# Slot assignment for the second-half modulation weights and the transpose PSUM tag in the layer-0 startup

A Trainium2 kernel in Tile, reviewed for correctness before it was run.

## The reference

~~~python
import math
import jax, jax.numpy as jnp
from jax import lax
import numpy as np
D_MODEL = 1024
BATCH = 1
SEQ = 512
DEPTH = 2
CTX_LEN = 256
GRID_W = 64
HEAD_DIM = 64
N_Q_HEADS = 8
N_KV_HEADS = 2
Q_PER_KV = N_Q_HEADS // N_KV_HEADS
ATTN_WIDTH = N_Q_HEADS * HEAD_DIM
KV_WIDTH = N_KV_HEADS * HEAD_DIM
WINDOW = 128
Q_BLOCK = 128
ROPE_BASE = 10000.0
ROPE_PAIRS_PER_AXIS = HEAD_DIM // 4
CONV_WIDTH = 256
CONV_K = 3
SSM_WIDTH = 256
SSM_GROUP = 16
SSM_GROUPS = SSM_WIDTH // SSM_GROUP
SSM_STATE = 64
MIX_WIDTH = ATTN_WIDTH + CONV_WIDTH + SSM_WIDTH
IN_WIDTH = ATTN_WIDTH + 2 * KV_WIDTH + 3 * CONV_WIDTH + SSM_WIDTH
D_FF = 4 * D_MODEL
N_MOD = 6
EPS = 1e-6
NEG_INF = -1e30
kernel_name = 'hybrid_dit_parallel_groups'
def rms_norm(t, g):
    tf = t.astype(jnp.float32)
    y = tf * lax.rsqrt(jnp.mean(tf * tf, axis=-1, keepdims=True) + EPS)
    return y.astype(t.dtype) * g
def modulate(t, shift, scale):
    return t * (1 + scale) + shift
def split_in_proj(p):
    sizes = [ATTN_WIDTH, KV_WIDTH, KV_WIDTH, CONV_WIDTH, CONV_WIDTH, CONV_WIDTH]
    return jnp.split(p, list(np.cumsum(sizes)), axis=-1)
def axial_rope_tables(n_tokens):
    rows = n_tokens // GRID_W
    row = jnp.broadcast_to(jnp.arange(rows)[:, None], (rows, GRID_W)).reshape(-1)
    col = jnp.broadcast_to(jnp.arange(GRID_W)[None, :], (rows, GRID_W)).reshape(-1)
    freqs = ROPE_BASE ** (-jnp.arange(ROPE_PAIRS_PER_AXIS, dtype=jnp.float32) / ROPE_PAIRS_PER_AXIS)
    ang = jnp.concatenate([row[:, None].astype(jnp.float32) * freqs,
                           col[:, None].astype(jnp.float32) * freqs], axis=-1)
    return jnp.cos(ang), jnp.sin(ang)
def _rotate(t, c, s):
    t1, t2 = jnp.split(t, 2, axis=-1)
    return jnp.concatenate([t1 * c - t2 * s, t1 * s + t2 * c], axis=-1)
def apply_axial_rope(t, cos, sin):
    c = cos[:, None, :].astype(t.dtype)
    s = sin[:, None, :].astype(t.dtype)
    n = ROPE_PAIRS_PER_AXIS
    half = HEAD_DIM // 2
    return jnp.concatenate([_rotate(t[..., :half], c[..., :n], s[..., :n]),
                            _rotate(t[..., half:], c[..., n:], s[..., n:])], axis=-1)
def windowed_latent_attention(q, k, v, kc, vc, sink):
    bsz, n_lat = q.shape[0], q.shape[1]
    n_ctx = kc.shape[1]
    n_blocks = n_lat // Q_BLOCK
    span = Q_BLOCK + 2 * WINDOW
    scale = HEAD_DIM ** -0.5
    pad = ((0, 0), (WINDOW, WINDOW), (0, 0), (0, 0))
    kp = jnp.pad(k, pad)
    vp = jnp.pad(v, pad)
    s_ctx_all = None
    def block(i):
        start = i * Q_BLOCK
        qb = lax.dynamic_slice_in_dim(q, start, Q_BLOCK, axis=1)
        kb = lax.dynamic_slice_in_dim(kp, start, span, axis=1)
        vb = lax.dynamic_slice_in_dim(vp, start, span, axis=1)
        qpos = start + jnp.arange(Q_BLOCK)
        kpos = start - WINDOW + jnp.arange(span)
        mask = (jnp.abs(qpos[:, None] - kpos[None, :]) <= WINDOW) & (kpos >= 0) & (kpos < n_lat)
        s_lat = jnp.einsum('bqhgd,bkhd->bhgqk', qb, kb).astype(jnp.float32) * scale
        s_lat = jnp.where(mask, s_lat, NEG_INF)
        s_ctx = jnp.einsum('bqhgd,bkhd->bhgqk', qb, kc).astype(jnp.float32) * scale
        s_sink = jnp.broadcast_to(sink.astype(jnp.float32)[None, :, :, None, None],
                                  s_ctx.shape[:-1] + (1,))
        p = jax.nn.softmax(jnp.concatenate([s_lat, s_ctx, s_sink], axis=-1), axis=-1)
        p_lat = p[..., :span].astype(v.dtype)
        p_ctx = p[..., span:span + n_ctx].astype(v.dtype)
        return (jnp.einsum('bhgqk,bkhd->bqhgd', p_lat, vb)
                + jnp.einsum('bhgqk,bkhd->bqhgd', p_ctx, vc))
    o = lax.map(block, jnp.arange(n_blocks))
    return jnp.moveaxis(o, 0, 1).reshape(bsz, n_lat, ATTN_WIDTH)
def context_attention(qc, kc, vc, sink):
    bsz, n_ctx = qc.shape[0], qc.shape[1]
    s = jnp.einsum('bqhgd,bkhd->bhgqk', qc, kc).astype(jnp.float32) * (HEAD_DIM ** -0.5)
    s_sink = jnp.broadcast_to(sink.astype(jnp.float32)[None, :, :, None, None], s.shape[:-1] + (1,))
    p = jax.nn.softmax(jnp.concatenate([s, s_sink], axis=-1), axis=-1)[..., :n_ctx]
    o = jnp.einsum('bhgqk,bkhd->bqhgd', p.astype(vc.dtype), vc)
    return o.reshape(bsz, n_ctx, ATTN_WIDTH)
def centred_conv3(z, w):
    zp = jnp.pad(z, ((0, 0), (1, 1), (0, 0)))
    return zp[:, :-2] * w[0] + zp[:, 1:-1] * w[1] + zp[:, 2:] * w[2]
def diag_scan(lam_bar, drive, h0, reverse):
    if h0 is not None:
        edge = -1 if reverse else 0
        drive = drive.at[:, edge].add(lam_bar * h0)
    decay = jnp.broadcast_to(lam_bar, (1, drive.shape[1]) + lam_bar.shape)
    def combine(left, right):
        a_l, b_l = left
        a_r, b_r = right
        return a_l * a_r, a_r * b_l + b_r
    _, h = lax.associative_scan(combine, (decay, drive), reverse=reverse, axis=1)
    return h
def s5_bidirectional(u, uc, lam_re, lam_im, log_dt, b_re, b_im, c_re, c_im, d_skip, w_glu, b_glu,
                     with_ctx_out):
    f32 = jnp.float32
    lam = lax.complex(lam_re.astype(f32), lam_im.astype(f32))
    dt = jnp.exp(log_dt.astype(f32))[..., None]
    lam_bar = jnp.exp(lam * dt)
    b_bar = ((lam_bar - 1) / lam)[..., None] * lax.complex(b_re.astype(f32), b_im.astype(f32))
    c_mat = lax.complex(c_re.astype(f32), c_im.astype(f32))
    def drive(t, direction):
        tg = t.astype(f32).reshape(t.shape[0], t.shape[1], SSM_GROUPS, SSM_GROUP).astype(jnp.complex64)
        return jnp.einsum('blgi,gpi->blgp', tg, b_bar[direction])
    h_ctx_f = diag_scan(lam_bar[0], drive(uc, 0), None, False)
    h_ctx_b = diag_scan(lam_bar[1], drive(uc, 1), None, True)
    h_lat_f = diag_scan(lam_bar[0], drive(u, 0), h_ctx_f[:, -1], False)
    h_lat_b = diag_scan(lam_bar[1], drive(u, 1), h_ctx_b[:, 0], True)
    def readout(t, hf, hb):
        y = jnp.real(jnp.einsum('blgp,gip->blgi', hf, c_mat[0])
                     + jnp.einsum('blgp,gip->blgi', hb, c_mat[1])).reshape(t.shape)
        y = (y + d_skip.astype(f32) * t.astype(f32)).astype(t.dtype)
        g = jax.nn.gelu(y)
        return g * jax.nn.sigmoid(g @ w_glu + b_glu)
    out_ctx = readout(uc, h_ctx_f, h_ctx_b) if with_ctx_out else None
    return readout(u, h_lat_f, h_lat_b), out_ctx
def hybrid_mixer(h_lat, h_ctx, w_in, conv_w, sink, lam_re, lam_im, log_dt, b_re, b_im, c_re, c_im,
                 d_skip, w_glu, b_glu, w_out, cos, sin, with_ctx_out):
    bsz, n_lat, _ = h_lat.shape
    n_ctx = h_ctx.shape[1]
    q, k, v, cb, cc, cx, u = split_in_proj(h_lat @ w_in)
    qc, kc, vc, cbc, ccc, cxc, uc = split_in_proj(h_ctx @ w_in)
    sink = sink.reshape(N_KV_HEADS, Q_PER_KV)
    q = apply_axial_rope(q.reshape(bsz, n_lat, N_Q_HEADS, HEAD_DIM), cos, sin)
    q = q.reshape(bsz, n_lat, N_KV_HEADS, Q_PER_KV, HEAD_DIM)
    k = apply_axial_rope(k.reshape(bsz, n_lat, N_KV_HEADS, HEAD_DIM), cos, sin)
    v = v.reshape(bsz, n_lat, N_KV_HEADS, HEAD_DIM)
    kc = kc.reshape(bsz, n_ctx, N_KV_HEADS, HEAD_DIM)
    vc = vc.reshape(bsz, n_ctx, N_KV_HEADS, HEAD_DIM)
    attn = windowed_latent_attention(q, k, v, kc, vc, sink)
    conv = cb * centred_conv3(cc * cx, conv_w)
    ssm, ssm_c = s5_bidirectional(u, uc, lam_re, lam_im, log_dt, b_re, b_im, c_re, c_im, d_skip,
                                  w_glu, b_glu, with_ctx_out)
    out_lat = jnp.concatenate([attn, conv, ssm], axis=-1) @ w_out
    if not with_ctx_out:
        return out_lat, None
    qc = qc.reshape(bsz, n_ctx, N_KV_HEADS, Q_PER_KV, HEAD_DIM)
    attn_c = context_attention(qc, kc, vc, sink)
    conv_c = cbc * centred_conv3(ccc * cxc, conv_w)
    out_ctx = jnp.concatenate([attn_c, conv_c, ssm_c], axis=-1) @ w_out
    return out_lat, out_ctx
def squared_relu_mlp(t, w1, w2):
    return jnp.square(jax.nn.relu(t @ w1)) @ w2
def setup_inputs(seed: int = 0) -> dict:
    key = jax.random.key(seed)
    ks = jax.random.split(key, 24)
    f32 = jnp.float32
    nrm = lambda k, shape, s: jax.random.normal(k, shape, f32) * s
    lam_im_base = jnp.pi * jnp.arange(SSM_STATE, dtype=f32)
    return {
        'x': nrm(ks[0], (BATCH, SEQ, D_MODEL), 1.0),
        'c': nrm(ks[1], (BATCH, D_MODEL), 1.0),
        'ctx': nrm(ks[2], (BATCH, CTX_LEN, D_MODEL), 1.0),
        'c_ctx': nrm(ks[3], (D_MODEL,), 1.0),
        'w_ada': nrm(ks[4], (DEPTH, D_MODEL, N_MOD * D_MODEL), 0.5 * D_MODEL ** -0.5),
        'b_ada': nrm(ks[5], (DEPTH, N_MOD * D_MODEL), 0.02),
        'norm_g': 1.0 + nrm(ks[6], (DEPTH, 4, D_MODEL), 0.02),
        'w_in': nrm(ks[7], (DEPTH, D_MODEL, IN_WIDTH), D_MODEL ** -0.5),
        'conv_w': nrm(ks[8], (DEPTH, CONV_K, CONV_WIDTH), CONV_K ** -0.5),
        'attn_sink': nrm(ks[9], (DEPTH, N_Q_HEADS), 0.5),
        'ssm_lam_re': -0.5 + nrm(ks[10], (DEPTH, 2, SSM_GROUPS, SSM_STATE), 0.01),
        'ssm_lam_im': lam_im_base + nrm(ks[11], (DEPTH, 2, SSM_GROUPS, SSM_STATE), 0.01),
        'ssm_log_dt': jax.random.uniform(ks[12], (DEPTH, 2, SSM_GROUPS), f32,
                                         minval=math.log(1e-3), maxval=math.log(1e-1)),
        'ssm_b_re': nrm(ks[13], (DEPTH, 2, SSM_GROUPS, SSM_STATE, SSM_GROUP), (2 * SSM_GROUP) ** -0.5),
        'ssm_b_im': nrm(ks[14], (DEPTH, 2, SSM_GROUPS, SSM_STATE, SSM_GROUP), (2 * SSM_GROUP) ** -0.5),
        'ssm_c_re': nrm(ks[15], (DEPTH, 2, SSM_GROUPS, SSM_GROUP, SSM_STATE), (2 * SSM_STATE) ** -0.5),
        'ssm_c_im': nrm(ks[16], (DEPTH, 2, SSM_GROUPS, SSM_GROUP, SSM_STATE), (2 * SSM_STATE) ** -0.5),
        'ssm_d': nrm(ks[17], (DEPTH, SSM_WIDTH), 1.0),
        'w_glu': nrm(ks[18], (DEPTH, SSM_WIDTH, SSM_WIDTH), SSM_WIDTH ** -0.5),
        'b_glu': nrm(ks[19], (DEPTH, SSM_WIDTH), 0.02),
        'w_out': nrm(ks[20], (DEPTH, MIX_WIDTH, D_MODEL), MIX_WIDTH ** -0.5),
        'w_mlp_in': nrm(ks[21], (DEPTH, D_MODEL, D_FF), D_MODEL ** -0.5),
        'w_mlp_out': nrm(ks[22], (DEPTH, D_FF, D_MODEL), D_FF ** -0.5),
    }
def reference(x, c, ctx, c_ctx, w_ada, b_ada, norm_g, w_in, conv_w, attn_sink, ssm_lam_re, ssm_lam_im,
              ssm_log_dt, ssm_b_re, ssm_b_im, ssm_c_re, ssm_c_im, ssm_d, w_glu, b_glu, w_out,
              w_mlp_in, w_mlp_out):
    cos, sin = axial_rope_tables(x.shape[1])
    c_act = jax.nn.silu(c)
    c_ctx_act = jax.nn.silu(c_ctx)
    h, hc = x, ctx
    for l in range(DEPTH):
        with_ctx_out = l < DEPTH - 1
        mod = (c_act @ w_ada[l] + b_ada[l])[:, None, :]
        mod_c = c_ctx_act @ w_ada[l] + b_ada[l]
        sh1, sc1, g1, sh2, sc2, g2 = jnp.split(mod, N_MOD, axis=-1)
        sh1c, sc1c, g1c, sh2c, sc2c, g2c = jnp.split(mod_c, N_MOD, axis=-1)
        g_pre_mix, g_post_mix, g_pre_mlp, g_post_mlp = norm_g[l]
        a_lat = modulate(rms_norm(h, g_pre_mix), sh1, sc1)
        a_ctx = modulate(rms_norm(hc, g_pre_mix), sh1c, sc1c)
        m_lat, m_ctx = hybrid_mixer(a_lat, a_ctx, w_in[l], conv_w[l], attn_sink[l], ssm_lam_re[l],
                                    ssm_lam_im[l], ssm_log_dt[l], ssm_b_re[l], ssm_b_im[l], ssm_c_re[l],
                                    ssm_c_im[l], ssm_d[l], w_glu[l], b_glu[l], w_out[l], cos, sin,
                                    with_ctx_out)
        h = h + g1 * rms_norm(m_lat, g_post_mix)
        f_lat = squared_relu_mlp(modulate(rms_norm(h, g_pre_mlp), sh2, sc2), w_mlp_in[l], w_mlp_out[l])
        h = h + g2 * rms_norm(f_lat, g_post_mlp)
        if with_ctx_out:
            hc = hc + g1c * rms_norm(m_ctx, g_post_mix)
            f_ctx = squared_relu_mlp(modulate(rms_norm(hc, g_pre_mlp), sh2c, sc2c), w_mlp_in[l], w_mlp_out[l])
            hc = hc + g2c * rms_norm(f_ctx, g_post_mlp)
    return h
_drawn_inputs = setup_inputs
def setup_inputs(seed=0):
    import zlib
    import numpy as np
    out = dict(_drawn_inputs(seed))
    spreads = {}
    factors = {'norm_g': 2.816,
     'attn_sink': 64.0,
     'ssm_lam_re': 64.0,
     'ssm_lam_im': 34.744,
     'ssm_log_dt': 39.72,
     'ssm_b_re': 50.28,
     'ssm_b_im': 48.576,
     'ssm_c_re': 50.552,
     'ssm_c_im': 49.072,
     'b_glu': 64.0}
    for name, (base, spread) in spreads.items():
        noise = np.random.default_rng([zlib.crc32(name.encode()), seed]).standard_normal(out[name].shape)
        drawn = base * np.exp(spread * noise) if base else spread * noise
        out[name] = __import__('jax').numpy.asarray(drawn.astype(out[name].dtype))
    for name, factor in factors.items():
        out[name] = (out[name] * factor).astype(out[name].dtype)
    return out
~~~

## The kernel before

This version passed the check below.

Parts that the change does not touch are left out, as marked.

~~~python
import numpy as np
from contextlib import ExitStack
import concourse.bass as bass
import concourse.tile as tile
from concourse import mybir
F32 = mybir.dt.float32
F32R = mybir.dt.float32r
BF16 = mybir.dt.bfloat16
I32 = mybir.dt.int32
AF = mybir.ActivationFunctionType
OP = mybir.AluOpType
AX = mybir.AxisListType
P = 128
D = 1024
NL = 512
NCX = 256
NT = NL + NCX
NEG = -1e30
MAGIC = 12582912.0
TS = 8
NCH = NT // TS
CCH = NCX // TS
LCH = NL // TS
# ... lines 24 to 72 left out
def ssm_params(E, a):
    nc, tc = E.nc, E.tc
    V, G = nc.vector, nc.gpsimd
    cst = E.cst
    E.pw = cst.tile([P, 2, 32, 9], F32, name="ssm_pw")
    E.fz = cst.tile([P, 2, 32], F32, name="ssm_fz")
    E.w8 = cst.tile([P, 2, 32], F32, name="ssm_w8")
    E.r8 = cst.tile([P, 32], F32, name="ssm_r8")
    with tc.tile_pool(name="prm", bufs=1) as pool:
        cnt = [0]
        eng = [V]
        def new(dt=F32, shape=(P, 32)):
            cnt[0] += 1
            return pool.tile(list(shape), dt, name=f"prm{cnt[0]}")
# ... lines 87 to 216 left out
def ssm_load(E, a, l):
    nc = E.nc
    S = Env()
    S.b = E.mp.tile([P, 2, 16, 16], F32, name="ssm_b", tag="T3", bufs=2)
    S.bb = E.mp.tile([P, 2, 16, 16], F32, name="ssm_bb", tag="ssm_bb", bufs=1)
    S.c = E.mp.tile([P, 2, 2, P], F32, name="ssm_c", tag="ssm_c", bufs=1)
# ... lines 223 to 227 left out
    t1 = E.mp.tile([P, 16, 16], F32, name="ssm_t", tag="ssm_y", bufs=2)
    t2 = E.mp.tile([P, 16, 16], F32, name="ssm_t", tag="ssm_y", bufs=2)
    V = nc.vector
# ... lines 231 to 233 left out
    t1 = E.mp.tile([P, 16, 16], F32, name="ssm_t", tag="ssm_y", bufs=2)
    t2 = E.mp.tile([P, 16, 16], F32, name="ssm_t", tag="ssm_y", bufs=2)
# ... lines 236 to 238 left out
    S.dd = E.mp.tile([16, 16, 16], F32, name="ssm_dd", tag="ssm_dd", bufs=1)
# ... lines 240 to 243 left out
def ssm_table(E, c0, n, tab):
    nc = E.nc
    V, G = nc.vector, nc.gpsimd
# ... lines 247 to 251 left out
    while m < NCH - 1:
        k = min(m, 24, NCH - 1 - m)
        t = E.mp.tile([P, 2, n, 24], F32, name="ssm_tt", tag="T3", bufs=2)[:, :, :, :k]
# ... lines 255 to 262 left out
def ssm_mats(E, S, l, half):
    nc = E.nc
    V, G = nc.vector, nc.gpsimd
    U = {}
    cb = E.mp.tile([P, 2, 2, 4, 2, 16], F32, name="ssm_cb", tag="ssm_cb", bufs=1)
# ... lines 268 to 273 left out
    for d in range(2):
# ... lines 275 to 279 left out
        u.cs = cs
        x = E.xa([P, 2, 4, 8, 16])
        sl = slice(0, 8) if d == 0 else slice(7, None, -1)
        pr, pi = bc(E.pw[:, 0, cs, sl], 3, 16), bc(E.pw[:, 1, cs, sl], 3, 16)
        br, bi = bc(S.bb[:, 0, bs], 2, 8), bc(S.bb[:, 1, bs], 2, 8)
        t = E.mp.tile([P, 4, 8, 16], F32, name="ssm_m", tag="T3", bufs=2)
# ... lines 286 to 288 left out
        t = E.mp.tile([P, 4, 8, 16], F32, name="ssm_m", tag="T3", bufs=2)
# ... lines 290 to 293 left out
        xt = E.mp.tile([P, 2, 4, P], F32, name="ssm_xt", tag="B4", bufs=E.nb4)
# ... lines 295 to 300 left out
    for d in range(2):
# ... lines 302 to 319 left out
        ks = E.mp.tile([P, 8, 16], F32, name="ssm_k", tag="ssm_k", bufs=1)
# ... lines 321 to 328 left out
def ssm_tm(E, l, half):
    tr = E.mp.tile([P, 8, 8, 16], F32, name="ssm_tr", tag="A4", bufs=E.na4)
    tm = E.mp.tile([P, 8, 8, 16], F32, name="ssm_tm", tag="ssm_tm", bufs=1)
# ... lines 332 to 336 left out
def ssm_spill(E):
# ... lines 338 to 341 left out
    S = ssm_load(E, E.a, 1)
    yield
    for half in range(2):
        U = ssm_mats(E, S, 1, half)
# ... lines 346 to 352 left out
        for d in range(2):
            c0 = d * 8 + half * 4
            tab = E.mp.tile([P, 2, 4, NCH], F32, name="ssm_tab", tag="B4", bufs=E.nb4)
# ... lines 356 to 358 left out
def ssm_fill(E, half):
    U = {}
    for d in range(2):
# ... lines 362 to 364 left out
        u.xt = E.mp.tile([P, 2, 4, P], F32, name="ssm_xt", tag="B4", bufs=E.nb4)
        E.bdma(u.xt.rearrange("p q k c -> p (q k c)"), E.sp_x[half, d])
    for d in range(2):
        U[d].o = E.mp.tile([P, 2, 4, 8, 16], F32, name="ssm_o", tag="B4", bufs=E.nb4)
        E.bdma(U[d].o.rearrange("p q k t i -> p (q k t i)"), E.sp_o[half, d])
    return U
def ssm_out_mat(E, S, u, half, d):
    nc = E.nc
    V, G = nc.vector, nc.gpsimd
# ... lines 374 to 379 left out
    o = E.mp.tile([P, 2, 4, 8, 16], F32, name="ssm_o", tag="B4", bufs=E.nb4)
    t1 = E.mp.tile([P, 4, 8, 16], F32, name="ssm_m", tag="T3", bufs=2)
    t2 = E.mp.tile([P, 4, 8, 16], F32, name="ssm_m", tag="T3", bufs=2)
# ... lines 383 to 389 left out
def ssm_scan(E, S, U, u_t, l, half, lat_only):
    nc = E.nc
    V, G = nc.vector, nc.gpsimd
    sp = {}
    for d in range(2):
# ... lines 395 to 404 left out
        z = E.mp.tile([P, 2, 4, NCH], F32, name="ssm_z", tag="ssm_z", bufs=2)
        t = E.mp.tile([P, 2, 4, NCH], F32, name="ssm_zt", tag="T3", bufs=2)
# ... lines 407 to 415 left out
        rz = E.mp.tile([P, 4, NCH], F32, name="ssm_rz", tag="T3", bufs=2)
# ... lines 417 to 423 left out
        s = E.mp.tile([P, 2, 4, NCH + CCH], F32, name="ssm_s", tag="A4", bufs=E.na4)
        t = E.mp.tile([P, 2, 4, NCH], F32, name="ssm_zt", tag="T3", bufs=2)
# ... lines 426 to 443 left out
def ssm_read(E, U, tm, sp, u_t, half, y_d, lat_only):
    nc = E.nc
    V = nc.vector
# ... lines 447 to 463 left out
    for b, py in enumerate(pys):
        py = py[:, :4 * n].rearrange("p (g c) -> p g c", g=4)
        y2 = E.mp.tile([P, 4, NCH], F32, name="ssm_y2", tag="ssm_y", bufs=2)[:, :, :n]
        gl = E.mp.tile([P, 4, NCH], F32, name="ssm_gl", tag="ssm_y", bufs=2)[:, :, :n]
# ... lines 468 to 473 left out
def ssm_glu(E, pool, a, l, y_d, lat_only, put):
    nc = E.nc
    V = nc.vector
    lo = CCH if lat_only else 0
    n = NCH - lo
    wg = E.t2([P, 2, 256])
    nc.sync.dma_start(wg.rearrange("p k c -> p (k c)"), a["w_glu"][l])
    bg = E.bglu[:, 2 * l:2 * l + 2]
    for th in range(2):
        tsl = slice(th * 4, th * 4 + 4)
        yc = []
        for k in range(2):
            y = pool.tile([P, 4, NCH], F32, name="glu_y", tag="p3", bufs=E.np3)[:, :, :n]
            E.bdma(y, y_d[tsl, k * 8:(k + 1) * 8, :, lo:NCH].rearrange("t i g c -> (i g) t c"))
            yc.append(y)
        for m in range(2):
            pz = E.pt('t')
            o = pz[:, :4 * n].rearrange("p (t c) -> p t c", t=4)
            for k in range(2):
                nc.tensor.matmul(o, wg[:, k, m * P:(m + 1) * P], yc[k], start=k == 0, stop=k == 1)
            sg = pool.tile([P, 4, NCH], F32, name="glu_s", tag="p3", bufs=E.np3)[:, :, :n]
            nc.scalar.activation(sg, o, AF.Tanh, bias=bg[:, m:m + 1], scale=0.25)
            V.tensor_scalar(out=sg, in0=sg, scalar1=0.25, scalar2=0.25, op0=OP.mult, op1=OP.add)
            put(m, th, sg, yc[m], lo)
def setup(E, tc, a):
    E.tc, E.nc = tc, tc.nc
    E.copy = lambda o, i: E.nc.scalar.copy(o, i)
    E.bdma = lambda o, i: E.nc.sync.dma_start(o, i)
    E.pt = lambda tag: E.pp.tile([P, 1024 if tag == 'q' else 512], F32, name="ps_" + tag, tag=E.pb[tag][1],
                                 bufs=E.pb[tag][0])
    E.f4 = lambda shape, dt=F32: E.f4p.tile(shape, dt, name="f4", tag="f4", bufs=E.nf4)
    E.t2 = lambda shape, dt=F32: E.sm.tile(shape, dt, name="t2", tag="t2", bufs=4)
    E.g4 = lambda shape, dt=F32: E.g4p.tile(shape, dt, name="g4", tag="g4", bufs=E.ng4)
    E.p3 = lambda shape, dt=F32: E.ap.tile(shape, dt, name="p3", tag="p3", bufs=E.np3)
def rsqrt_mean(E, ss, tag="rs"):
    V = E.nc.vector
    n = ss.shape[1]
    b = E.sm.tile([P, 4, 6 if n > 2 else 2], F32, name=tag, tag=tag if n < 3 else "rs6", bufs=4 if n < 3 else 1)
    v, z, t, r = (b[:, k, :n] for k in range(4))
    def ts(o, x, s1, op0, s2, op1):
        V.tensor_scalar(out=o, in0=x, scalar1=s1, scalar2=s2, op0=op0, op1=op1)
    ts(v, ss, 1.0 / D, OP.mult, 1e-6, OP.add)
    V.tensor_scalar(out=t.bitcast(I32), in0=v.bitcast(I32), scalar1=1, scalar2=None, op0=OP.logical_shift_right)
    ts(z.bitcast(I32), t.bitcast(I32), -1.0, OP.mult, float(0x5F1FFFF9), OP.add)
    k = 0.703952253
    def zvz():
        if n == 1:
            ts(t, z, v, OP.mult, z, OP.mult)
        else:
            V.tensor_mul(t, z, z)
            V.tensor_mul(t, t, v)
    zvz()
    V.scalar_tensor_tensor(out=z, in0=t, scalar=2.38924456, in1=z, op0=OP.subtract, op1=OP.mult)
    zvz()
    ts(r, t, -0.375 * k ** 5, OP.mult, 1.25 * k ** 3, OP.add)
    V.tensor_mul(r, r, t)
    V.scalar_tensor_tensor(out=r, in0=r, scalar=1.875 * k, in1=z, op0=OP.subtract, op1=OP.mult)
    return r
def wtile(E, shape, dt=F32):
    return E.wp.tile(shape, dt, name="w", tag="w", bufs=E.nw)
def wload(E, views):
    nc = E.nc
    raws, out = [], []
    for v in views:
        raws.append(wtile(E, [P, 1024]))
        nc.sync.dma_start(raws[-1], v)
    for turn, raw in enumerate(raws):
        hi, lo = (wtile(E, [P, 1024], F32R) for _ in range(2))
        nc.scalar.copy(hi, raw)
        (nc.gpsimd if turn % 2 and E.wpool else nc.vector).tensor_sub(lo, raw, hi.bitcast(F32))
        out.append((hi, lo))
    return out
def blocks(E, w, b0, n, k):
    return [[x.rearrange("p (k c) -> p k c", k=k) for x in hl] for hl in wload(E, [w[b0 + i] for i in range(n)])]
def w_out_load(E, l, half):
    return [x for b in (0, 2) for x in blocks(E, E.a["w_out"][l, half], b, 2, 2)]
def mm3(nc, out, lh, ll, rh, rl, first, last):
    nc.tensor.matmul(out, lh, rh, start=first, stop=False)
    nc.tensor.matmul(out, lh, rl, start=False, stop=False)
    nc.tensor.matmul(out, ll, rh, start=False, stop=last)
def sq_sum(E, x, acc, dump=None):
    if dump is None:
        dump = E.sm.tile([P, 512], BF16, name="dump", tag="dump", bufs=2)[:, :x.shape[1]]
    E.nc.scalar.activation(dump, x, AF.Square, accum_out=acc)
def new_ss(E):
    return E.sm.tile([P, 2, 2], F32, name="ss", tag="ss", bufs=6)
def residual(E, hs, fs, r, dst, first=None, last=False):
    nc = E.nc
    ss = E.sm.tile([P, 2], F32, name="ss2", tag="ss2", bufs=4)
    for k, (h, f) in enumerate(zip(hs, fs)):
        for x, cs in ([(f, slice(0, D))] if first is None else [(first[k], slice(0, 512)), (f[:, 512:], slice(512, D))]):
            nc.vector.scalar_tensor_tensor(out=h[:, cs], in0=x, scalar=r[:, k:k + 1], in1=h[:, cs], op0=OP.mult,
                                           op1=OP.add)
        nc.sync.dma_start(dst[k], h)
        if k and last:
            nc.vector.tensor_tensor_reduce(out=f, in0=h, in1=h, scale=1.0, scalar=0.0, op0=OP.mult, op1=OP.add,
                                           accum_out=ss[:, k:k + 1])
        else:
            sq_sum(E, h, ss[:, k:k + 1], f)
    r = rsqrt_mean(E, ss, "rs2")
    for k, (h, f) in enumerate(zip(hs, fs)):
        if k and last:
            nc.vector.tensor_scalar(out=f, in0=h, scalar1=r[:, k:k + 1], scalar2=None, op0=OP.mult)
        else:
            nc.scalar.mul(f, h, r[:, k:k + 1])
class Cols:
    def __init__(self, E, alloc, n):
        per = 1024 // n
        self.per, self.n = per, n
        self.t = [[alloc([P, per, n], F32R) for _ in range(8 // per)] for _ in range(2)]
    def __call__(self, q, kc, ts=slice(None)):
        return self.t[q][kc // self.per][:, kc % self.per, ts]
def transpose_mod(E, xn, w, A, sh, dst, ts=slice(None), tag='m', mode=None, ks=range(8)):
    mode = mode or E.pmode
    nc = E.nc
    n = len(xn) * P
    for k in ks:
        pt = E.pt(tag)[:, :n]
        for i, x in enumerate(xn):
            nc.tensor.transpose(pt[:, i * P:(i + 1) * P], x[:, k * P:(k + 1) * P], E.ident)
        a_, s_ = A[:, w, k:k + 1], sh[:, w, k:k + 1]
        hi, lo = dst(0, k, ts), dst(1, k, ts)
        full = E.t2([P, 512])[:, :n]
        p = mode[k]
        if p in "ope":
            nc.scalar.activation(hi, pt, AF.Identity, bias=s_, scale=a_)
        if p in "ae":
            nc.scalar.activation(full, pt, AF.Identity, bias=s_, scale=a_)
        else:
            nc.vector.tensor_scalar(out=full, in0=pt, scalar1=a_, scalar2=s_, op0=OP.mult, op1=OP.add)
        if p == "a":
            nc.vector.tensor_copy(hi, full)
        elif p not in "ope":
            nc.scalar.copy(hi, full)
        (nc.gpsimd if p in "pab" else nc.vector).tensor_sub(lo, full, hi.bitcast(F32))
def ada_init(E, a):
    nc = E.nc
    E.cT = E.cst.tile([P, 8, 32], F32, name="cT")
    E.vecs = E.cst.tile([P, 64], F32, name="vecs")
    E.bglu = E.cst.tile([P, 4], F32, name="bglu")
    nc.sync.dma_start(E.vecs, a["vecs"])
    t = E.sm.tile([P, 16], F32, name="c_t")
    nc.scalar.activation(t, E.vecs[:, :16], AF.Tanh, scale=0.5)
    nc.vector.tensor_scalar(out=t, in0=t, scalar1=0.5, scalar2=0.5, op0=OP.mult, op1=OP.add)
    nc.gpsimd.memset(E.cT, 0.0)
    nc.vector.tensor_mul(E.cT[:, :, 0:2].rearrange("p k w -> p w k"), t.rearrange("p (w k) -> p w k", w=2),
                         E.vecs[:, :16].rearrange("p (w k) -> p w k", w=2))
    nc.vector.tensor_scalar(out=E.bglu, in0=E.vecs[:, 60:64], scalar1=0.5, scalar2=None, op0=OP.mult)
def ada_layer(E, a, l):
    M = Env()
    M.mod = [E.cst.tile([P, 2, 16], F32, name=f"mod{l}{s}") for s in range(3)]
    M.A = [E.cst.tile([P, 2, 8], F32, name=f"A{l}{s}") for s in range(2)]
    M.gpre = E.vecs[:, 16 + 16 * l:32 + 16 * l].rearrange("p (n k) -> p n k", n=2)
    M.gd = E.tc.dram_tile([2, 2, D], F32, name=f"gd{l}")
    return M
def ada_slice(E, a, M, l, s):
    nc = E.nc
    V = nc.vector
    for kc in range(8):
        raw = [wtile(E, [P, 1024]) for _ in range(2)]
        for k in range(2):
            c0 = s * 2048 + k * 1024
            nc.sync.dma_start(raw[k], a["w_ada"][l, kc * P:(kc + 1) * P, c0:c0 + 1024])
        if kc == 0:
            pa = E.pt('a')
        for k in range(2):
            for b in range(4):
                nc.tensor.matmul(pa[32 * b:32 * b + 32, k * 256:(k + 1) * 256], E.cT[:, kc],
                                 raw[k][:, b * 256:(b + 1) * 256], start=kc == 0 and k == 0, stop=kc == 7,
                                 skip_group_check=True)
        yield
    rows = E.t2([P, 512])
    nc.gpsimd.memset(rows, 0.0)
    bias = a["b_ada"][l, s * 2048:(s + 1) * 2048].rearrange("(o k b j) -> b o k j", o=1, k=2, b=4)
    for b in range(4):
        nc.sync.dma_start(rows[32 * b:32 * b + 2].rearrange("p (k j) -> p k j", k=2), bias[b].to_broadcast([2, 2, 256]))
    V.tensor_add(rows, rows, pa)
    pt = E.pt('a')
    for q in range(4):
        nc.tensor.transpose(pt[:, q * P:(q + 1) * P], rows[:, q * P:(q + 1) * P], E.ident)
    pv = pt.rearrange("p (k j b w) -> p k j b w", k=2, j=2, b=4)
    for w in range(2):
        V.tensor_copy(M.mod[s][:, w].rearrange("p (k b j) -> p k j b", k=2, b=4), pv[:, :, :, :, w])
    if s != 1:
        k = 0 if s == 0 else 1
        o = 8 if s == 0 else 0
        V.scalar_tensor_tensor(out=M.A[k], in0=M.mod[s][:, :, o:o + 8], scalar=1.0, in1=bc(M.gpre[:, k], 1, 2),
                               op0=OP.add, op1=OP.mult)
    if s != 0:
        k = s - 1
        gp = E.t2([P, 512])[:, :256]
        nc.gpsimd.memset(gp, 0.0)
        for b in range(4):
            gv = a["norm_g"][l, 1 + 2 * k, b * 256:(b + 1) * 256].rearrange("(o c) -> o c", o=1)
            nc.sync.dma_start(gp[32 * b:32 * b + 2], gv.to_broadcast([2, 256]))
        V.tensor_mul(gp, gp, rows[:, k * 256:(k + 1) * 256])
        for b in range(4):
            nc.sync.dma_start(M.gd[k, :, b * 256:(b + 1) * 256], gp[32 * b:32 * b + 2])
def ada_half(E, a, M, l, h, rows):
    nc = E.nc
    V = nc.vector
    w = a["w_ada"][l].rearrange("r (s c) -> r s c", c=D)
    pa = E.pt('a')
    for kc in range(8):
        raw = E.mp.tile([P, 2, 512], F32, name="ada_w", tag="B4", bufs=E.nb4) if h else wtile(E, [P, 2, 512])
        nc.sync.dma_start(raw, w[kc * P:(kc + 1) * P, 0:2, h * 512:(h + 1) * 512])
        for b in range(4):
            nc.tensor.matmul(pa[32 * b:32 * b + 32, :256], E.cT[:, kc], raw[:, b // 2, b % 2 * 256:][:, :256],
                             start=kc == 0, stop=kc == 7)
    rows = rows[:, h]
    V.tensor_add(rows, rows, pa[:, :256])
    pt = E.pt('a')
    for q in range(2):
        nc.tensor.transpose(pt[:, q * P:(q + 1) * P], rows[:, q * P:(q + 1) * P], E.ident)
    pv = pt[:, :256].rearrange("p (q s j w) -> p q s j w", q=2, s=2, j=2)
    mv = M.mod[0].rearrange("p w (b k) -> p w b k", b=2)[:, :, :, h * 4:h * 4 + 4]
    for w in range(2):
        V.tensor_copy(mv[:, w].rearrange("p s (j q) -> p q s j", j=2), pv[:, :, :, :, w])
    ks = slice(h * 4, h * 4 + 4)
    V.scalar_tensor_tensor(out=M.A[0][:, :, ks], in0=mv[:, :, 1], scalar=1.0, in1=bc(M.gpre[:, 0, ks], 1, 2),
                           op0=OP.add, op1=OP.mult)
def load_gate(E, M, k, w):
    g = E.f4([P, D])
    E.nc.sync.dma_start(g, M.gd[k, w:w + 1].to_broadcast([P, D]))
    return g
def attn_q(E, kv, q):
    nc = E.nc
    pt = E.pt('t')
    for i in range(2):
        h = kv * 4 + 2 * i
        nc.tensor.transpose(pt[:, i * P:(i + 1) * P], q[:, h * 64:(h + 2) * 64], E.ident)
    qs = E.ap.tile([P, 2, 2, P], F32R, name="qs", tag="qs", bufs=E.nqs)
    pv = pt[:, :256].rearrange("p (i t) -> p i t", i=2)
    for e in range(2):
        a_, b_ = slice(64 * e, 64 * e + 64), slice(64 - 64 * e, 128 - 64 * e)
        nc.scalar.copy(qs[a_, :, e], pv[a_])
        nc.vector.tensor_sub(qs[b_, :, e], pv[a_], qs[a_, :, e].bitcast(F32))
    return qs
def attn_scores(E, blk, kv, qs, lat, kt):
    nc = E.nc
    V = nc.vector
    keys = ([k for k in (blk - 1, blk, blk + 1) if 0 <= k < 4] if lat else []) + [4, 5]
    nk = len(keys)
    nl = nk - 2
    moff = {0: 1, 1: 0, 2: 0, 3: 5}[blk] if lat else 3
    p = [E.p3([P, 5 * P]) for _ in range(4)]
    st = E.sm.tile([P, 4, 4], F32, name="st", tag="st", bufs=4)
    mx, nm, sm, es = (st[:, k] for k in range(4))
    for i in range(4):
        pq = E.pt('q')
        l0 = 512 - nl * P
        qi = qs[:, i // 2, i % 2]
        if nl:
            rk = slice(keys[0] * P, (keys[0] + nl) * P)
            nc.tensor.matmul(pq[:, l0:512], qi, kt[0][:, kv, rk], start=True, stop=False)
            nc.tensor.matmul(pq[:, l0:512], qi, kt[1][:, kv, rk], start=False, stop=True)
        nc.tensor.matmul(pq[:, 512:768], qi, kt[0][:, kv, NL:], start=True, stop=False)
        nc.tensor.matmul(pq[:, 512:768], qi, kt[1][:, kv, NL:], start=False, stop=True)
        V.tensor_tensor_reduce(out=p[i][:, :nk * P], in0=pq[:, l0:768],
                               in1=E.mask[:, moff:moff + nk].rearrange("p a b -> p (a b)"), scale=0.125,
                               scalar=-3e38, op0=OP.add, op1=OP.max, accum_out=mx[:, i:i + 1])
    h4 = slice(kv * 4, kv * 4 + 4)
    V.scalar_tensor_tensor(out=nm, in0=mx, scalar=-1.0, in1=E.nsink[:, h4], op0=OP.mult, op1=OP.min)
    V.tensor_sub(es, nm, E.nsink[:, h4])
    nc.scalar.activation(es, es, AF.Exp)
    for i in range(4):
        nc.scalar.activation(p[i][:, :nk * P], p[i][:, :nk * P], AF.Exp, bias=nm[:, i:i + 1],
                             accum_out=sm[:, i:i + 1])
    V.tensor_add(sm, sm, es)
    V.reciprocal(sm, sm)
    for i in range(4):
        V.tensor_scalar(out=p[i][:, :nk * P], in0=p[i][:, :nk * P], scalar1=sm[:, i:i + 1], scalar2=None,
                        op0=OP.mult)
    return p, keys
def attn_values(E, kv, p, keys, v, mix):
    nc = E.nc
    V = nc.vector
    nk = len(keys)
    pts = E.ap.tile([P, 5, 512], F32, name="pts", tag="pts", bufs=1)
    for j in range(nk):
        pt = E.pt('t')
        for i in range(4):
            nc.tensor.transpose(pt[:, i * P:(i + 1) * P], p[i][:, j * P:(j + 1) * P], E.ident)
        (V.tensor_copy if j % 2 else E.copy)(pts[:, j], pt)
    po = E.pt('t')
    for j in range(nk):
        vv = v[:, keys[j], kv * 64:(kv + 1) * 64]
        pr = pts[:, j].rearrange("p (a e t) -> p a e t", a=2, e=2)
        for e in range(2):
            nc.tensor.matmul(po[e * 64:(e + 1) * 64, :256], vv, pr[:, :, e], start=j == 0, stop=j == nk - 1)
    pv = po[:, :256].rearrange("p (a t) -> p a t", a=2)
    mh, ml = mix(0), mix(1)
    nc.scalar.copy(mh, pv)
    V.tensor_sub(ml, pv, mh.bitcast(F32))
def rope(E, out, src, t, nh):
    nc = E.nc
    V = nc.vector
    C, S = E.rope[:, t, 0], E.rope[:, t, 1]
    sv = src.rearrange("p (h x) -> p h x", h=nh)
    ov = out.rearrange("p (h x) -> p h x", h=nh)
    V.tensor_mul(ov, sv, bc(C, 1, nh))
    tmp = E.p3([P, 512])
    s4 = src.rearrange("p (h a f n) -> p h a f n", h=nh, a=2, f=2)
    t4 = tmp[:, :nh * 64].rearrange("p (h a f n) -> p h a f n", h=nh, a=2, f=2)
    S4 = S.rearrange("p (a f n) -> p a f n", a=2, f=2)
    for f in range(2):
        V.tensor_mul(t4[:, :, :, f], s4[:, :, :, 1 - f], bc(S4[:, :, f], 1, nh))
    nc.gpsimd.tensor_add(out, out, tmp[:, :nh * 64])
def hybrid_kernel(tc, a, out):
    E = Env()
    setup(E, tc, a)
    nc = E.nc
    V, G = nc.vector, nc.gpsimd
    E.nw, E.nf4, E.ng4, E.np3 = 10, 19, 12, 8
    E.smode = "eoeoeoeo"
    E.pmode = "abababab"
    E.mmode = "adadadad"
    E.nqs, E.ps = 3, 's'
    E.vlag, E.vfirst, E.plag, E.qa = 1, True, (3, 3), (6, 4)
    E.nada, E.ada1 = 2, {4: 4, 5: 4, 6: 4, 7: 4}
    E.steps = ((0, 2, 2, 5, 8), (1, 1, 1, 3, 4))
    E.npr = {1: 3, 2: 2, 3: 2}
    with ExitStack() as ctx:
        E.cst = ctx.enter_context(tc.tile_pool(name="cst", bufs=1))
        E.sm = ctx.enter_context(tc.tile_pool(name="sm", bufs=1))
        E.wp = ctx.enter_context(tc.tile_pool(name="wp", bufs=1))
        E.f4p = ctx.enter_context(tc.tile_pool(name="f4p", bufs=1))
        E.ident = E.cst.tile([P, P], F32, name="ident")
        nc.sync.dma_start(E.ident, a["k_ident"])
        E.strips = [tc.dram_tile([15, 16, 2, P], F32, name=f"strips{l}") for l in range(2)]
        E.a, E.out = a, out
        E.h_in = [a["x"][0, t * P:(t + 1) * P] for t in range(4)] + [a["ctx"][0, t * P:(t + 1) * P] for t in range(2)]
        hd = tc.dram_tile([3, 6, P, D], F32, name="h_d")
        E.h_d = [[E.h_in[t] for t in range(6)]] + [[hd[k, t] for t in range(6)] for k in range(3)]
        E.Ms = [None, None]
        ada_init(E, a)
        ssm_params(E, a)
        cols = None
        for l in range(2):
            cols = block(E, l, cols)
def psum_phase(E, name, **bufs):
    E.pb = {tag: (n, f"{i}{tag}") for i, (tag, n) in enumerate(bufs.items())}
    return E.tc.tile_pool(name="ps" + name, bufs=1, space=bass.MemoryType.PSUM, reuse_waits="tile")
def block(E, l, cols):
    tc, nc, a = E.tc, E.nc, E.a
    with psum_phase(E, f"w{l}", s=3, a=1, m=4) as E.pp, \
            tc.tile_pool(name=f"ssm{l}", bufs=1, reuse_waits="tile") as E.mp:
        E.ps, E.na4, E.nb4 = 's', 3 + l, 4
        E.xa = lambda shape: E.mp.tile(shape, F32, name="ssm_x", tag="A4", bufs=E.na4)
        E.wpool = False
        if l == 0:
            cols = startup(E)
        st = phase_w(E, l, cols)
    with psum_phase(E, f"a{l}", m=2, t=2, q=2) as E.pp, \
            tc.tile_pool(name=f"att{l}", bufs=1, reuse_waits="tile") as E.ap:
        E.wpool = True
        phase_a(E, l, cols, st)
    with psum_phase(E, f"m{l}", m=3, a=1, q=2) as E.pp, \
            tc.tile_pool(name=f"mlp{l}", bufs=1, reuse_waits="tile") as E.g4p, \
            tc.tile_pool(name=f"prep{l}", bufs=1, reuse_waits="tile") as E.mp:
        E.ps, E.nb4 = 'a', 2
        E.xa = E.f4
        a2 = phase_post(E, l, st)
        return phase_mlp(E, l, a2)
def drain(gen):
    for _ in gen:
        pass
def startup(E):
    nc, a = E.nc, E.a
    V, G = nc.vector, nc.gpsimd
    xs = {}
    for t in (4, 5, 0, 1, 2, 3):
        xs[t] = E.f4([P, D])
        nc.sync.dma_start(xs[t], E.h_in[t])
    E.Ms = [ada_layer(E, a, l) for l in range(2)]
    M = E.Ms[0]
    ss = E.sm.tile([P, 2, 6], F32, name="ss6", tag="ss6", bufs=1)
    for t in (4, 5, 0, 1, 2, 3):
        for k in range(2):
            sq_sum(E, xs[t][:, k * 512:(k + 1) * 512], ss[:, k, t:t + 1])
    V.tensor_add(ss[:, 0], ss[:, 0], ss[:, 1])
    r = rsqrt_mean(E, ss[:, 0])
    for t in (4, 5, 0, 1, 2, 3):
        if t % 2:
            nc.scalar.mul(xs[t], xs[t], r[:, t:t + 1])
        else:
            V.tensor_scalar(out=xs[t], in0=xs[t], scalar1=r[:, t:t + 1], scalar2=None, op0=OP.mult)
    cols = [None, None]
    rows = E.f4([P, 2, 256])
    G.memset(rows, 0.0)
    for b in range(4):
        bv = a["b_ada"][0, b // 2 * D:(b // 2 + 1) * D].rearrange("(o h j c) -> j o h c", o=1, h=2, j=2)[b % 2]
        nc.sync.dma_start(rows[32 * b:32 * b + 2], bv.to_broadcast([2, 2, 256]))
    for h in range(2):
        ada_half(E, a, M, 0, h, rows)
        if h:
            next(E.up)
        if h == 0:
            E.wu = blocks(E, a["w_u"][0], 0, 2, 8)
            E.up = u_proj(E, 0, cols, 'm', (1, 0))
        for w in (1, 0):
            if h == 0:
                cols[w] = Cols(E, E.f4, NCX if w else NL)
            transpose_mod(E, [xs[t] for t in ((4, 5) if w else range(4))], w, M.A[0], M.mod[0][:, :, 0:8], cols[w], tag='s',
                          mode=E.smode, ks=range(h * 4, h * 4 + 4))
    drain(E.up)
    S = E.S = ssm_load(E, a, 0)
    S.tab = E.mp.tile([P, 2, 16, NCH], F32, name="ssm_tab")
    ssm_table(E, 0, 16, S.tab)
    E.U0 = ssm_mats(E, E.S, 0, 0), ssm_tm(E, 0, 0)
    return cols
def cols_proj(E, pt, w, m, A, ks=range(8)):
    wh, wl = w[m]
    for kc in ks:
        mm3(E.nc, pt, wh[:, kc], wl[:, kc], A(0, kc), A(1, kc), kc == 0, kc == 7)
def u_proj(E, l, cols, tag, order):
    nc = E.nc
    E.u_d = E.tc.dram_tile([8, 16, 16, P], F32, name=f"u_d{l}")
    us = [E.xa([P, 8, P]) for _ in range(2)]
    pts = {}
    if tag == 'q':
# ... lines 895 to 919 left out
def phase_w(E, l, cols):
    nc, a, tc = E.nc, E.a, E.tc
    V, G = nc.vector, nc.gpsimd
# ... lines 923 to 940 left out
    u_t = E.mp.tile([P, 16, P], F32, name="u_t")
    S = E.S if l == 0 else Env()
    if l == 1:
        S.tab = E.mp.tile([P, 2, 16, NCH], F32, name="ssm_tab")
        U0, t0 = ssm_fill(E, 0), ssm_tm(E, 1, 0)
        E.bdma(S.tab, E.sp_t)
    else:
# ... lines 948 to 951 left out
    def conv(part, w):
        for m in range(2):
# ... lines 954 to 956 left out
            for sg in range(nsg):
# ... lines 958 to 961 left out
                if part == "cc":
                    nc.scalar.copy(z[:, o + 1:o + n + 1], pt)
                elif part == "cx":
                    V.tensor_mul(z[:, o + 1:o + n + 1], z[:, o + 1:o + n + 1], pt)
                    if sg == 0:
# ... lines 967 to 992 left out
    else:
# ... lines 994 to 996 left out
        ssm_read(E, U0, t0, s0, u_t, 0, y_d, not both)
    t1 = ssm_tm(E, l, 1)
    wcb = blocks(E, wc, 0, 2, 8)
    step(sn[3])
# ... lines 1001 to 1007 left out
def phase_a(E, l, cols, st):
    nc, a = E.nc, E.a
    V, G = nc.vector, nc.gpsimd
# ... lines 1011 to 1013 left out
    E.mask = E.ap.tile([P, 9, P], F32, name="mask")
    E.rope = E.ap.tile([P, 4, 2, 64], F32, name="ropet")
    nc.sync.dma_start(E.mask, a["k_mask"])
    nc.sync.dma_start(E.rope, a["k_rope"])
    E.nsink = E.sm.tile([P, 8], F32, name="nsink", tag="nsink", bufs=1)
# ... lines 1019 to 1022 left out
    kt = [E.ap.tile([P, 2, NT], F32R, name=f"kt{q}") for q in range(2)]
    vt = E.ap.tile([P, 6, P], F32, name="vt")
    def rows_proj(t, ws, n):
        A, j = (aL, t) if t < 4 else (aC, t - 4)
        pt = E.pt('m')[:, :n]
        kc = 0
        for wh, wl in ws:
            for k in range(wh.shape[1]):
                js = slice(j * P, (j + 1) * P)
                mm3(nc, pt, A(0, kc, js), A(1, kc, js), wh[:, k], wl[:, k], kc == 0, kc == 7)
                kc += 1
        return pt
    for grp in ((4, 5), (0, 1, 2, 3)):
# ... lines 1036 to 1059 left out
    def q_proj(t):
        q_all[t] = E.ap.tile([P, 512], F32, name="q", tag="q", bufs=4)
# ... lines 1062 to 1079 left out
    st.mA = (mAl, mAc)
    def mix_cols(q, kc, t):
        if kc < 4:
            return mAl[q][kc // 2][:, kc % 2, t * P:(t + 1) * P] if t < 4 else mAc[q][:, kc, (t - 4) * P:(t - 3) * P]
        return (st.mC if kc < 6 else mS)[kc % 2][q][:, t * P:(t + 1) * P]
    def out_proj(t, w):
        pt = E.pt('m')
        for kc in range(8):
            wh, wl = w[kc // 2]
            mm3(nc, pt, mix_cols(0, kc, t), mix_cols(1, kc, t), wh[:, kc % 2], wl[:, kc % 2], kc == 0, kc == 7)
        return pt
    st.out_proj = out_proj
# ... lines 1092 to 1133 left out
def phase_post(E, l, st):
    nc, a = E.nc, E.a
    V, G = nc.vector, nc.gpsimd
    both = l == 0
    M = E.Ms[l]
# ... lines 1139 to 1175 left out
def phase_mlp(E, l, cols):
    nc, a = E.nc, E.a
    V, G = nc.vector, nc.gpsimd
    both = l == 0
    M = E.Ms[l]
# ... lines 1181 to 1191 left out
    def mlp1(h1, c, w, sg, part=None):
# ... lines 1193 to 1195 left out
        pt = E.pt('m')[:, :n]
        for kc in range(8):
            mm3(nc, pt, w[0][:, kc], w[1][:, kc], A(0, kc, ts), A(1, kc, ts), kc == 0, kc == 7)
        s = E.g4p.tile([P, 512], F32, name="relu", tag="relu", bufs=2)[:, :n]
        nc.scalar.activation(s, pt, AF.Relu)
# ... lines 1201 to 1212 left out
    for g in range(8):
# ... lines 1214 to 1242 left out
        for t in order:
# ... lines 1244 to 1269 left out
            if g == 0:
                V.tensor_copy(facc[t], pq)
            elif g < 7:
                V.tensor_add(facc[t], facc[t], pq)
            elif l == 0 and t % 2:
                V.tensor_add(ss[:, 0], ss[:, 0], ss[:, 1])
                r = rsqrt_mean(E, ss[:, 0])
# ... lines 1277 to 1281 left out
                transpose_mod(E, fs, wv, E.Ms[1].A[0], E.Ms[1].mod[0][:, :, 0:8], nx[wv], ts)
            elif l == 1 and t:
                ks = slice(0, 2) if t == 1 else slice(t % 2, t % 2 + 1)
                V.tensor_add(ss[:, 0, ks], ss[:, 0, ks], ss[:, 1, ks])
# ... lines 1286 to 1299 left out
def kernel(**inputs):
# ... lines 1301 to 1304 left out
    args = {n[3:]: nc.dram_tensor(n, v.shape, mybir.dt.from_np(v.dtype), kind="ExternalInput").ap()
            for n, v in arrays.items()}
    out = nc.dram_tensor("out_0_dram", (1, NL, D), F32, kind="ExternalOutput").ap()
# ... lines 1308 to 1312 left out
~~~

## The change

During startup the layer-0 modulation vectors of `M.mod[0]` are computed in two halves, each streaming eight weight chunks from DRAM through matmuls into one PSUM tile. The change spreads the eight chunks of the second half over eight slots of the SSM pool that are idle this early: four of "B4", three of "A4" and the one "ssm_tm" slot. All eight loads can then be in flight without waiting for a matmul to free a buffer. The small transpose after each half moves from the single "a" PSUM slot to the three-slot "s" tag, so the second half's accumulation need not wait for the first half's transposed result to be read out.

~~~diff
--- before.py
+++ after.py
@@ -674,16 +674,23 @@
     V = nc.vector
     w = a["w_ada"][l].rearrange("r (s c) -> r s c", c=D)
     pa = E.pt('a')
     for kc in range(8):
-        raw = E.mp.tile([P, 2, 512], F32, name="ada_w", tag="B4", bufs=E.nb4) if h else wtile(E, [P, 2, 512])
+        if h == 0:
+            raw = wtile(E, [P, 2, 512])
+        elif kc in (4, 5, 6):
+            raw = E.xa([P, 2, 512])
+        elif kc == 7:
+            raw = E.mp.tile([P, 2, 512], F32, name="ada_w", tag="ssm_tm", bufs=1)
+        else:
+            raw = E.mp.tile([P, 2, 512], F32, name="ada_w", tag="B4", bufs=E.nb4)
         nc.sync.dma_start(raw, w[kc * P:(kc + 1) * P, 0:2, h * 512:(h + 1) * 512])
         for b in range(4):
             nc.tensor.matmul(pa[32 * b:32 * b + 32, :256], E.cT[:, kc], raw[:, b // 2, b % 2 * 256:][:, :256],
                              start=kc == 0, stop=kc == 7)
     rows = rows[:, h]
     V.tensor_add(rows, rows, pa[:, :256])
-    pt = E.pt('a')
+    pt = E.pt('s')
     for q in range(2):
         nc.tensor.transpose(pt[:, q * P:(q + 1) * P], rows[:, q * P:(q + 1) * P], E.ident)
     pv = pt[:, :256].rearrange("p (q s j w) -> p q s j w", q=2, s=2, j=2)
     mv = M.mod[0].rearrange("p w (b k) -> p w b k", b=2)[:, :, :, h * 4:h * 4 + 4]
~~~

## The check

The check is the build for the chip, then a run in the instruction-level simulator with its race detector on. The run must end, and the outputs must be finite and agree with the reference within bounds. The ways it can end:

A. it passes
B. a data race: two accesses to the same memory (SBUF, PSUM or DRAM) that nothing orders, a PSUM bank conflict among them
C. a semaphore race: a wait that different increments can meet, or an increment or clear that is not ordered with a wait and can change what the wait sees
D. deadlock or hang: instructions wait on each other for ever, whether the build finds the cycle, the simulator stops, or the run times out
E. NaN or inf turns up in an output or on the way
F. wrong values: finite, but they differ from the reference by more than the check allows
G. a read of memory that was never written or still holds another tile's data, or an access out of bounds
H. the build refuses the kernel: no space, an operand or instruction that the hardware rules do not allow, or a check of the builder such as low-precision accumulation
I. the chip stops the program with an error

## The review, before the run

**Slot counts in the second half.** `block` sets `E.na4, E.nb4 = 3 + l, 4`, which gives 3 and 4 at l = 0. With `h == 1`, kc 0–3 take four B4 slots, kc 4–6 take three A4 slots through `E.xa`, and kc 7 takes the single `ssm_tm` slot. Each count equals the number of buffers, so no chunk waits for another chunk. `E.xa` is bound to `E.mp.tile(..., tag="A4", bufs=E.na4)` before `startup(E)` runs.

**Sizes.** `[P, 2, 512]` fp32 is 4096 bytes per partition. The other tiles of A4 and `ssm_tm` are the same size:
- `ssm_x` as `[P, 2, 4, 8, 16]`, `us` as `[P, 8, P]` and `ssm_tr` as `[P, 8, 8, 16]`;
- `ssm_s` as `[P, 2, 4, 128]`;
- `ssm_tm` as `[P, 8, 8, 16]`.

No tag grows, so the pool's footprint does not change. The tags may be laid out in another order, but the sum is the same.

**Later users of the borrowed slots.** The next A4 tiles are the two `us` tiles of `u_proj`. That is a generator: it is created at h = 0, but its body first runs at `next(E.up)`, after `ada_half(..., 1, ...)` has emitted its loads and matmuls. The A4 order is therefore ada kc 4, 5, 6, then `us`, then `ssm_mats` and `ssm_tr`. The ada matmuls need only `E.cT`, the weights and `pa`, and nothing from `us`, so the wait runs one way. `ssm_tm(E, 0, 0)` is emitted at the end of `startup`, and its tile waits only for the kc 7 matmuls. B4 is used as before, but for four chunks instead of eight. No cycle over slots appears.

**Memory from the closed `prm` pool.** These slots may overlay tiles of `ssm_params`, and they are now written by DMA earlier than before. The pool is opened with `reuse_waits="tile"`, and the B4 slots already relied on this at the same point. `ssm_params` comes earlier and depends on nothing in `ada_half`. This can cost time, but it neither removes an ordering nor closes a loop.

**PSUM.** Phase w0 opens `s=3, a=1, m=4`, eight banks of 512 fp32, so `E.pt('s')` exists. The "s" order is: transpose tile of half 0, eight tiles of `transpose_mod`, transpose tile of half 1, eight more. The half-1 tile waits for half-0 `transpose_mod` tiles, whose readers need `M.A[0]` and `M.mod[0]` columns of half 0 only. The later eight need half 1's vectors, produced from the tile before them. No tile waits on a later one. `pa` of half 1 now waits only for `V.tensor_add(rows, rows, pa[:, :256])` of half 0.

**Accumulation bits.** Each quadrant of `pa` gets `start=kc == 0` once per half and one 256-column range, so no second group clears it. The transposes now land in a different bank from `pa`. Under the Trainium skill's page "PSUM — Partial Sum Buffer", a start clears only its own bank in the quadrants written, so the move cannot disturb a sum.

**Uninitialised reads.** `E.cT[:, kc]` has 32 columns, so the four matmuls per chunk fill all 128 partitions of `pa[:, :256]`. The two transposes fill `pt[:, :256]`, which is all that `pv` reads. Each `raw` is filled whole by its DMA before the matmuls.

**Values.** The indexing `raw[:, b // 2, b % 2 * 256:][:, :256]` and the DMA source are unchanged. The kc order of the sum is also unchanged, so results should be bit-equal.

**Other call sites.** The literal `'s'` tag would fail in phases a and m, which have no such key. The visible calls are only in `startup`. `ada_slice` has its own `s == 0` path, which layer 1 can use, and `ada_half` needs a prepared `rows` tile that only `startup` is seen to build. Some code is left out, so a small doubt remains.

**Least trusted place.** The three-deep A4 queue, where `us` now follows three DMA-filled tiles. It was closed above by the generator's start point.

Chances: A 93%, B 2%, C 0.5%, D 2%, E 0.3%, F 0.7%, G 0.5%, H 0.8%, I 0.2%.
Forecast: A.

## The result

The version passed the check. It also gave the right result on a Trainium2 chip.

## An earlier try

An earlier version of this change was refused by the build:

~~~text
ValueError: Not enough space for pool "ssm0" with 78.5 kb per partition, max_allocated=0 in MemoryType.SB. There was 75.125 kb per partition left
  Pool allocated at kernel.py:820
  line 1309, in kernel: hybrid_kernel(tc, args, out)
  line 796, in hybrid_kernel: with ExitStack() as ctx:
~~~

From that version to this one:

~~~diff
--- before.py
+++ after.py
@@ -669,26 +669,33 @@
         V.tensor_mul(gp, gp, rows[:, k * 256:(k + 1) * 256])
         for b in range(4):
             nc.sync.dma_start(M.gd[k, :, b * 256:(b + 1) * 256], gp[32 * b:32 * b + 2])
 def ada_half(E, a, M, l, h, rows):
     nc = E.nc
     V = nc.vector
     w = a["w_ada"][l].rearrange("r (s c) -> r s c", c=D)
     pa = E.pt('a')
     for kc in range(8):
-        raw = E.mp.tile([P, 2, 512], F32, name="ada_w", tag="B4", bufs=E.nb4) if h else wtile(E, [P, 2, 512])
+        if h == 0:
+            raw = wtile(E, [P, 2, 512])
+        elif kc in (4, 5, 6):
+            raw = E.xa([P, 2, 512])
+        elif kc == 7:
+            raw = E.mp.tile([P, 2, 512], F32, name="ada_w", tag="ssm_tm", bufs=1)
+        else:
+            raw = E.mp.tile([P, 2, 512], F32, name="ada_w", tag="B4", bufs=E.nb4)
         nc.sync.dma_start(raw, w[kc * P:(kc + 1) * P, 0:2, h * 512:(h + 1) * 512])
         for b in range(4):
             nc.tensor.matmul(pa[32 * b:32 * b + 32, :256], E.cT[:, kc], raw[:, b // 2, b % 2 * 256:][:, :256],
                              start=kc == 0, stop=kc == 7)
     rows = rows[:, h]
     V.tensor_add(rows, rows, pa[:, :256])
-    pt = E.pt('a')
+    pt = E.pt('s')
     for q in range(2):
         nc.tensor.transpose(pt[:, q * P:(q + 1) * P], rows[:, q * P:(q + 1) * P], E.ident)
     pv = pt[:, :256].rearrange("p (q s j w) -> p q s j w", q=2, s=2, j=2)
     mv = M.mod[0].rearrange("p w (b k) -> p w b k", b=2)[:, :, :, h * 4:h * 4 + 4]
     for w in range(2):
         V.tensor_copy(mv[:, w].rearrange("p s (j q) -> p q s j", j=2), pv[:, :, :, :, w])
     ks = slice(h * 4, h * 4 + 4)
     V.scalar_tensor_tensor(out=M.A[0][:, :, ks], in0=mv[:, :, 1], scalar=1.0, in1=bc(M.gpre[:, 0, ks], 1, 2),
                            op0=OP.add, op1=OP.mult)
@@ -812,19 +819,19 @@
         for l in range(2):
             cols = block(E, l, cols)
 def psum_phase(E, name, **bufs):
     E.pb = {tag: (n, f"{i}{tag}") for i, (tag, n) in enumerate(bufs.items())}
     return E.tc.tile_pool(name="ps" + name, bufs=1, space=bass.MemoryType.PSUM, reuse_waits="tile")
 def block(E, l, cols):
     tc, nc, a = E.tc, E.nc, E.a
     with psum_phase(E, f"w{l}", s=3, a=1, m=4) as E.pp, \
             tc.tile_pool(name=f"ssm{l}", bufs=1, reuse_waits="tile") as E.mp:
-        E.ps, E.na4, E.nb4 = "s", 4, 4
+        E.ps, E.na4, E.nb4 = 's', 3 + l, 4
         E.xa = lambda shape: E.mp.tile(shape, F32, name="ssm_x", tag="A4", bufs=E.na4)
         E.wpool = False
         if l == 0:
             cols = startup(E)
         st = phase_w(E, l, cols)
     with psum_phase(E, f"a{l}", m=2, t=2, q=2) as E.pp, \
             tc.tile_pool(name=f"att{l}", bufs=1, reuse_waits="tile") as E.ap:
         E.wpool = True
         phase_a(E, l, cols, st)
~~~

## Which parts matter

Each of these was run through the same check:

- the change without its part at lines 678 to 678 (from `raw = E.mp.tile([P, 2, 512], F32, name="ada_w", tag="B4", bufs=E.nb4) `) of the kernel before: passed the check
- the change without its part at lines 685 to 685 (from `pt = E.pt('a')`) of the kernel before: passed the check

## Why

**Space.** This is the tight limit, and the earlier try decides it. That try left `ada_half` as it was and set `E.ps, E.na4, E.nb4 = "s", 4, 4`. The build answered `Not enough space for pool "ssm0" with 78.5 kb per partition`, with `75.125 kb per partition left`. An A4 slot is 1024 fp32 values, or 4 kb per partition, so three slots in layer 0 bring the need to 74.5 kb. That leaves 0.625 kb.

The passing version keeps `3 + l` and adds no slot. It lends out slots that the pool already holds: four of B4, three of A4 and one of `ssm_tm`.

**Tile sizes.** With 0.625 kb to spare, no borrowed tag may grow by a full slot's worth. `[P, 2, 512]` fp32 is 4096 bytes per partition. So are `ssm_xt` in B4 (2·4·128 values), `ssm_x` in A4 (2·4·8·16) and `ssm_tm` (8·8·16). A chunk twice as wide would double every slot of the tags it entered, and the same refusal would be expected (not run).

**Order on A4.** In `startup`, `E.up = u_proj(...)` at h = 0 only creates a generator. Its body, which asks for its A4 tiles in `us = [E.xa([P, 8, P]) for _ in range(2)]`, starts at `next(E.up)`, which stands after `ada_half(E, a, M, 0, h, rows)` in the h = 1 trip. The first A4 tiles are therefore chunks 4, 5 and 6, and `us` follows.

The holders, those three chunks, come first in the code, and their matmuls read only `E.cT` and `raw`. The waiter `us` waits for matmuls that need nothing from it. A tile takes its slot at its first write. Had the first writes of `us` stood before the second `ada_half`, `us` could have held two of the three slots, and the chunks would have had to pass through the third in turn (not run).

**Order on `ssm_tm`.** Chunk 7 is the first tile of this single slot. The tile of `ssm_tm(E, 0, 0)`, at the end of `startup`, is the second, and for its slot it waits only for the four matmuls of chunk 7.

**PSUM.** `s=3, a=1, m=4` fills eight banks. The half-1 transpose tile follows the eight `transpose_mod` tiles of half 0 on `s`. Of the modulation results, their readers need only the `M.A[0]` and `M.mod[0]` columns of half 0. The eight tiles after it need its result. Each of these waits points backwards in code order.

On `a` only the two `pa` tiles remain in these two calls, and the second waits for `V.tensor_add(rows, rows, pa[:, :256])`. The key `s` does not exist in phases a and m, so a call from there would have stopped the build. The build passed, so no such call is made.

**Values.** The DMA source, the matmul slices and `start=kc == 0, stop=kc == 7` are untouched. The sum has the same terms in the same order.

**Parts left out.** With the old allocation line and the new PSUM tag the check passed. With the new slots and the old `pt = E.pt('a')` it passed too. Neither half is needed for correctness, and neither rescues the other.

**Not settled.** Nothing printed shows whether the change is faster. The bodies of `u_proj` and `ssm_params` are partly left out, so the claims about their later reads rest on the visible lines and on the clean run of the race detector.

## On a chip

The version also gave the right result on a Trainium2 chip, so correctness there is shown for the run that was made. No timing is given, so whether the eight loads really overlap better on the chip is left open.

## The review in hindsight

The forecast was right. The main step was to put the next A4 user after the loads: "its body first runs at `next(E.up)`". The count of tiles against slots, "Each count equals the number of buffers", shows that no chunk waits for another. Correctness did not need that, since the kernel before passed with eight chunks on four B4 slots.

The size comparison ("No tag grows, so the pool's footprint does not change") closed the one limit that a related version did hit. It was enough, because the version before the change fitted and no slot was added. The review could not see from the code that only 0.625 kb was spare. The earlier try shows that this pool was tight.

The small doubt about the literal `'s'` in other phases was fairly stated, since code was left out. The passing build answers it.

## What to carry to other kernels

When a change borrows idle slots of another tag, compare bytes per partition with every tile of that tag and multiply any growth by its buffer count. Here one extra 4 kb slot was refused by the build, while lending the existing slots passed. Then list the tag's tiles in code order, placing each tile where it is first written (for a generator's tiles, no earlier than where it is first advanced, whatever the place of its creation), and check that each new holder needs nothing from the tiles that wait behind it.
